# A change to a kernel

A Trainium2 kernel in raw Bass. Each change is traced through the code before it is run; then its result is given, and at the end why.

## The inputs

From the reference program:

~~~python
D_MODEL = 1024
BATCH = 1
SEQ = 256
DEPTH = 4
N_MIXERS = 3
FOX_HEADS = 16
FOX_HEAD_DIM = D_MODEL // FOX_HEADS
Q_BLOCK = 128
S5_GROUP = 16
S5_GROUPS = D_MODEL // S5_GROUP
S5_STATE = 64
SCAN_CHUNK = 128
POOL_WINDOWS = (2, 4, 8, 16)
POOL_GROUP = D_MODEL // len(POOL_WINDOWS)
D_FF = ((8 * D_MODEL + 3 * 256 - 1) // (3 * 256)) * 256
DN_ALPHA = (2.0 * DEPTH) ** 0.25
DN_BETA = (8.0 * DEPTH) ** -0.25
LN_EPS = 1e-5
N_FOX = (DEPTH + 2) // 3
N_S5 = (DEPTH + 1) // 3
N_POOL = DEPTH // 3
kernel_name = "fox_s5_pool_interleaved_deepnorm"
_drawn_inputs = setup_inputs
def setup_inputs(seed: int = 0) -> dict:
    key = jax.random.key(seed)
    ks = jax.random.split(key, 32)
    f32 = jnp.float32
    def nrm(k, shape, sc):
        return jax.random.normal(k, shape, f32) * sc
    d = D_MODEL
    a_im_base = math.pi * jnp.arange(S5_STATE, dtype=f32)
    return {
        "x": nrm(ks[0], (BATCH, SEQ, d), 1.0),
        "ln_g": 1.0 + nrm(ks[1], (DEPTH, 2, d), 0.02),
        "ln_b": nrm(ks[2], (DEPTH, 2, d), 0.02),
        "fox_w_qkv": nrm(ks[3], (N_FOX, d, 3 * d), d ** -0.5),
        "fox_w_f": nrm(ks[4], (N_FOX, d, FOX_HEADS), 0.1 * d ** -0.5),
        "fox_b_f": jax.random.uniform(ks[5], (N_FOX, FOX_HEADS), f32, 1.0, 6.0),
        "fox_w_o": nrm(ks[6], (N_FOX, d, d), DN_BETA * d ** -0.5),
        "s5_w_in": nrm(ks[7], (N_S5, d, d), d ** -0.5),
        "s5_a_re": -0.5 + nrm(ks[8], (N_S5, S5_GROUPS, S5_STATE), 0.01),
        "s5_a_im": a_im_base + nrm(ks[9], (N_S5, S5_GROUPS, S5_STATE), 0.01),
        "s5_log_dt": jax.random.uniform(ks[10], (N_S5, S5_GROUPS), f32, math.log(1e-3), math.log(1e-1)),
        "s5_b_re": nrm(ks[11], (N_S5, S5_GROUPS, S5_STATE, S5_GROUP), (2 * S5_GROUP) ** -0.5),
        "s5_b_im": nrm(ks[12], (N_S5, S5_GROUPS, S5_STATE, S5_GROUP), (2 * S5_GROUP) ** -0.5),
        "s5_c_re": nrm(ks[13], (N_S5, S5_GROUPS, S5_GROUP, S5_STATE), S5_STATE ** -0.5),
        "s5_c_im": nrm(ks[14], (N_S5, S5_GROUPS, S5_GROUP, S5_STATE), S5_STATE ** -0.5),
        "s5_d": nrm(ks[15], (N_S5, d), 1.0),
        "s5_w_glu": nrm(ks[16], (N_S5, d, 2 * d), DN_BETA * d ** -0.5),
        "s5_b_glu": nrm(ks[17], (N_S5, 2 * d), 0.02),
        "pool_w_in": nrm(ks[18], (N_POOL, d, d), d ** -0.5),
        "pool_w_grp": nrm(ks[19], (N_POOL, len(POOL_WINDOWS), POOL_GROUP, POOL_GROUP), POOL_GROUP ** -0.5),
        "pool_scale": 1.0 + nrm(ks[20], (N_POOL, d), 0.02),
        "pool_w_out": nrm(ks[21], (N_POOL, d, d), DN_BETA * d ** -0.5),
        "ffn_w1": nrm(ks[22], (DEPTH, d, D_FF), d ** -0.5),
        "ffn_w3": nrm(ks[23], (DEPTH, d, D_FF), d ** -0.5),
        "ffn_w2": nrm(ks[24], (DEPTH, D_FF, d), DN_BETA * D_FF ** -0.5),
    }
def setup_inputs(seed=0):
    import zlib
    import numpy as np
    out = dict(_drawn_inputs(seed))
    spreads = {}
    factors = {'fox_w_f': 37.087,
     's5_a_re': 64.0,
     's5_a_im': 64.0,
     's5_log_dt': 64.0,
     's5_b_re': 64.0,
     's5_b_im': 64.0,
     's5_c_re': 64.0,
     's5_c_im': 64.0,
     's5_b_glu': 28.294,
     'pool_scale': 76.324}
    for name, (base, spread) in spreads.items():
        noise = np.random.default_rng([zlib.crc32(name.encode()), seed]).standard_normal(out[name].shape)
        drawn = base * np.exp(spread * noise) if base else spread * noise
        out[name] = __import__('jax').numpy.asarray(drawn.astype(out[name].dtype))
    for name, factor in factors.items():
        out[name] = (out[name] * factor).astype(out[name].dtype)
    return out
~~~

## The kernel

This version passes the check below. Parts that the changes do not touch are left out, as marked.

~~~python
from contextlib import ExitStack
import numpy as np
import concourse.bass as bass
from concourse import mybir
F32 = mybir.dt.float32
F32R = mybir.dt.float32r
I32 = mybir.dt.int32
ALU = mybir.AluOpType
ACT = mybir.ActivationFunctionType
AX_X = mybir.AxisListType.X
P = 128
SEQ = 256
D = 1024
KC = D // P
TM = SEQ // P
HALF = 512
# ... lines 17 to 19 left out
HEADS, HD = 16, 64
PAIRS = HEADS // 2
GROUPS, GC, ST = 64, 16, 64
STEP = P // GC
NBLK = SEQ // STEP
# ... lines 25 to 28 left out
RAW = 6
SPL = 3
# ... lines 31 to 36 left out
C_ID = 0
# ... lines 38 to 45 left out
C_N = C_INV + 4 * 16
# ... lines 47 to 65 left out
def build(nc, t, layers=DEPTH, last_ffn=True):
    starts = []
    at = 0
# ... lines 69 to 71 left out
    n_tiles = at
    n_ln = 2 * layers
    with ExitStack() as ctx:
        def sb(name, shape, dt=F32):
            return ctx.enter_context(nc.sbuf_tensor(name, shape, dt))
        def sem(name):
            return ctx.enter_context(nc.semaphore(name))
        bank = [ctx.enter_context(nc.psum_tensor(f"bank{i}", [P, HALF], F32)) for i in range(8)]
        cst = sb("cst", [P, C_N])
        raw = sb("raw", [P, RAW, D])
        whi = sb("whi", [P, SPL, D], F32R)
        wlo = sb("wlo", [P, SPL, D], F32R)
        x_tm = sb("x_tm", [P, TM, D])
        with ExitStack() as inner:
            xhi = inner.enter_context(nc.sbuf_tensor("xhi", [P, KC, SEQ], F32R))
            xlo = inner.enter_context(nc.sbuf_tensor("xlo", [P, KC, SEQ], F32R))
# ... lines 88 to 95 stand in the diff
        std = sb("std", [P, TM, 1])
        rstd = sb("rstd", [P, TM, 1])
        nmr = sb("nmr", [P, 1])
        slot = [sb(f"slot{i}", [P, 2 * D]) for i in range(5)]
        smx = sb("smx", [P, 2, 8])
        wf = sb("wf", [P, 2, KC, HEADS])
        bf = sb("bf", [HEADS, 2])
        prm = sb("prm", [P, 3, GROUPS])
        dcol = sb("dcol", [P, 16])
        lam = sb("lam", [P, 2, STEP, GROUPS])
        pscale = sb("pscale", [P, KC])
        mag8 = sb("mag8", [P, GROUPS])
        turn = sb("turn", [P, GROUPS])
        def overlay(*specs):
            with ExitStack() as inner:
                return [inner.enter_context(nc.sbuf_tensor(n, s, d)) for n, s, d in specs]
        KQ = HD + HEADS
        ohi, olo = overlay(("ohi", [P, KC, SEQ], F32R), ("olo", [P, KC, SEQ], F32R))
        cosT, sinT = overlay(("cosT", [P, GROUPS, NBLK], F32), ("sinT", [P, GROUPS, NBLK], F32))
        sb("held", [P, 2 * KC * SEQ])
        qa, ka, vt, sc, pT, zg, ones = overlay(
            ("qa", [KQ, HEADS, SEQ], F32), ("ka", [KQ, HEADS, SEQ], F32), ("vt", [P, TM, D], F32),
# ... lines 118 to 127 stand in the diff
        raw_landed = [sem(f"raw_landed{i}") for i in range(RAW)]
        w_hi, w_lo, w_used = sem("w_hi"), sem("w_lo"), sem("w_used")
        small_landed = sem("small_landed")
        later_landed, x_landed, bglu_landed = sem("later_landed"), sem("x_landed"), sem("bglu_landed")
        ones_set = sem("ones_set")
        sub_done = sem("sub_done")
        var_ready, std_ready, rstd_ready = sem("var_ready"), sem("std_ready"), sem("rstd_ready")
        xn_ready = [sem("xn0_ready"), sem("xn1_ready")]
        xval_ready = [sem("xval_dve"), sem("xval_act")]
        xnT_ready, xhi_ready, xT_ready = sem("xnT_ready"), sem("xhi_ready"), sem("xT_ready")
        gb_landed, x_ready = sem("gb_landed"), sem("x_ready")
        silu_ready = sem("silu_ready")
        h_ready, hhi_ready, hlo_ready = sem("h_ready"), sem("hhi_ready"), sem("hlo_ready")
        dve_own, act_own, pool_own = sem("dve_own"), sem("act_own"), sem("pool_own")
        stored = sem("stored")
        gate_ps, gate_z, gate_l, ka_rows, qa_rows = sem("gate_ps"), sem("gate_z"), sem("gate_l"), sem("ka_rows"), sem("qa_rows")
        v_sb, q_sb, k_sb = sem("v_sb"), sem("q_sb"), sem("k_sb")
        s_ps, s_sb, e_sb, p_sb = sem("s_ps"), sem("s_sb"), sem("e_sb"), sem("p_sb")
        pT_ps, pT_sb, o_ps, ohi_sb, olo_sb = sem("pT_ps"), sem("pT_sb"), sem("o_ps"), sem("ohi_sb"), sem("olo_sb")
        prm_act, prm_dve = sem("prm_act"), sem("prm_dve")
        lam_ready, zz_ready, bc_scaled, b0_copied, turns = sem("lam_ready"), sem("zz_ready"), sem("bc_scaled"), sem("b0_copied"), sem("turns")
        wb_ps, bt_sb, bt_made, m_ps, m_sb, m_d, m_st, zero_st, tables = (
# ... lines 150 to 156 stand in the diff
        pads_zero = sem("pads_zero")
        pu_sb, pm_sb, phi_sb, plo_sb = sem("pu_sb"), sem("pm_sb"), sem("phi_sb"), sem("plo_sb")
        pg_ps, zhi_sb, zlo_sb = sem("pg_ps"), sem("zhi_sb"), sem("zlo_sb")
        ident = cst[:, C_ID:C_ID + P]
        sgn = cst[:, C_SGN:C_SGN + 1]
        nsgn = cst[:, C_NSGN:C_NSGN + 1]
        def g3(s, a=0, n=GROUPS, w=NBLK):
            return slot[s][:, a:a + n * w].rearrange("p (g n) -> p g n", g=n)
        u_tm = slot[0][:, :].rearrange("p (m d) -> p m d", m=TM)
# ... lines 166 to 178 stand in the diff
        FIRST = [(cst[:, :], t["consts"]), (ln_col[:, :, :, :], t["ln_col"]), (wf[:, :, :, :], t["wf"]), (bf[:, :], t["bf"]),
                 (prm[:, :, :], t["s5_prm"])]
        LATER = [(dcol[:, :], t["s5_dcol"]), (slot[1][:, :], t["s5_B"]), (slot[3][:, :], t["s5_C"]),
                 (pscale[:, :], t["pool_scale"])]
        ctx.enter_context(nc.allow_low_precision(reason="float32r halves of float32 values"))
        block = ctx.enter_context(nc.Block())
        @block.sync
        def _(sp):
            sp.dma_start(x_tm[:, :, :], t["x"].rearrange("(m p) d -> p m d", m=TM)).then_inc(x_landed, 16)
            for dst, src in FIRST:
                sp.dma_start(dst, src).then_inc(small_landed, 16)
            for c in range(RAW):
                sp.dma_start(raw[:, c, :], t["w"][c]).then_inc(raw_landed[c], 16)
# ... lines 192 to 218 stand in the diff
            if layers > 1:
                nc.gpsimd.memset(slot[2][:, 0:D], 0.0).then_inc(pool_own, 1)
                pool.wait_ge(pool_own, 1)
                for k in range(8):
                    pool.dma_start(t["toep"][:, k * D:(k + 1) * D], slot[2][:, 0:D]).then_inc(zero_st, 16)
                pool.wait_ge(zero_st, 16 * 8)
            own = [1 if layers > 1 else 0]
            def step(ins):
                own[0] += 1
                ins.then_inc(pool_own, 1)
                pool.wait_ge(pool_own, own[0])
# ... lines 230 to 238 left out
            def s5_parameters():
                G = GROUPS
# ... lines 241 to 324 left out
        def _(act):
            nxt = [0]
            own = [0]
            def step(ins):
                own[0] += 1
                ins.then_inc(act_own, 1)
                act.wait_ge(act_own, own[0])
# ... lines 332 to 336 left out
            def hi_to(c):
                while nxt[0] <= min(c, n_tiles - 1):
                    hi(nxt[0])
                    nxt[0] += 1
            def ln(n, ahead):
# ... lines 342 to 352 left out
                for b in range(4):
                    if b % 2:
                        act.wait_ge(xnT_ready, 4 * (n + 1) + b + 1)
                        for q in range(2):
                            cols = slice(q * SEQ, (q + 1) * SEQ)
# ... lines 358 to 408 left out
            def fox(l, f):
# ... lines 410 to 419 left out
                for j in range(2):
                    act.wait_ge(w_used, T0 + KC)
                    nc.scalar.copy(vt[:, 0, j * HALF:(j + 1) * HALF], bank[j][:, :]).then_inc(v_sb, 1)
                E1 = PAIRS * f
                E2 = HEADS * f
                for j in range(PAIRS + 2):
# ... lines 426 to 428 left out
                    if j < PAIRS:
                        act.wait_ge(w_used, tq + 1)
                        for s in range(2):
                            nc.scalar.copy(qa[0:HD, 2 * j + s, :], bank[4][s * HD:(s + 1) * HD, 0:SEQ]).then_inc(q_sb, 1)
                        hi_to(tq + 3)
                    if j >= 2:
                        for s in range(2):
# ... lines 436 to 438 left out
                            nc.scalar.copy(pT[:, s, :], bank[s][:, 0:3 * P]).then_inc(pT_sb, 1)
                    if 1 <= j <= PAIRS:
                        for s in range(2):
                            act.wait_ge(s_sb, E2 + 2 * (j - 1) + s + 1)
                            nc.scalar.activation(sc[:, s, 0:P], sc[:, s, 0:P], ACT.Exp, scale=0.125,
                                                 bias=smx[:, s, 2:3], accum_out=smx[:, s, 4:5])
                            nc.scalar.activation(sc[:, s, P:3 * P], sc[:, s, P:3 * P], ACT.Exp, scale=0.125,
                                                 bias=smx[:, s, 3:4], accum_out=smx[:, s, 5:6]).then_inc(e_sb, 1)
                    if j >= 2:
                        act.wait_ge(o_ps, E1 + j - 1)
                        nc.scalar.copy(ohi[:, j - 2, :], bank[2 + j % 2][:, 0:SEQ]).then_inc(ohi_sb, 1)
                for c in range(KC - 1):
# ... lines 451 to 485 stand in the diff
                    for m in range(TM):
                        if m == 0:
                            act.wait_ge(glu_ps, j + 1)
                        else:
                            act.wait_ge(w_used, T0 + KC + (j + 1) * KC)
                        nc.scalar.activation(slot[1][:, (2 * j + m) * HALF:(2 * j + m + 1) * HALF], bank[4 - 4 * j + 2 * m + 1][:, :], ACT.Sigmoid).then_inc(sig_sb, 1)
            def poolmix(l):
                T0 = starts[l]
                act.wait_ge(later_landed, 16 * len(LATER))
                act.wait_ge(pads_zero, 1)
                for c in range(KC):
                    hi_to(T0 + c + 2)
                    act.wait_ge(w_used, T0 + c + 1)
                    if c >= 2:
                        act.wait_ge(pm_sb, c - 1)
                    nc.scalar.copy(ub[c % 2][:, PADT:], bank[c % 2][:, 0:SEQ]).then_inc(pu_sb, 1)
                    if c >= 1:
                        act.wait_ge(pm_sb, c)
                        nc.scalar.copy(ohi[:, c - 1, :], slot[3][:, ((c - 1) % 2) * SEQ:((c - 1) % 2 + 1) * SEQ]).then_inc(phi_sb, 1)
                act.wait_ge(pm_sb, KC)
                nc.scalar.copy(ohi[:, KC - 1, :], slot[3][:, ((KC - 1) % 2) * SEQ:((KC - 1) % 2 + 1) * SEQ]).then_inc(phi_sb, 1)
                for c in range(2):
                    hi_to(T0 + KC + c + 2)
                    for e in range(4):
# ... lines 510 to 512 left out
                        else:
                            act.wait_ge(w_used, T0 + KC + c + 1)
                        nc.scalar.activation(xhi[:, q, :], bank[4 + q % 4][:, 0:SEQ], ACT.Copy, scale=pscale[:, q:q + 1]).then_inc(zhi_sb, 1)
# ... lines 516 to 540 left out
        def _(dve):
# ... lines 542 to 544 left out
            def step(ins):
                own[0] += 1
                ins.then_inc(dve_own, 1)
                dve.wait_ge(dve_own, own[0])
# ... lines 549 to 556 left out
            def lo_to(c):
                while nxt[0] <= min(c, n_tiles - 1):
                    lo(nxt[0])
                    nxt[0] += 1
            def residual(n, m, j, src):
                if n > 0 and j == 0:
                    dve.wait_ge(x_ready, TM * (n - 1) + m + 1)
                cols = slice(j * HALF, (j + 1) * HALF)
                step(V.scalar_tensor_tensor(res[:, m, cols], x_tm[:, m, cols], ALPHA, src, ALU.mult, ALU.add))
                return V.bn_stats(stats[:, m, j, :], res[:, m, cols])
            def x_affine(n, i):
                m, part = i // 2, i % 2
                if part == 0:
                    dve.wait_ge(gb_landed, 32 * (n + 1))
                    dve.wait_ge(xn_ready[m], n + 1)
                    mark(V.tensor_tensor(x_tm[:, m, :], res[:, m, :], gb[:, 0, :], ALU.mult))
                else:
                    marked()
                    V.tensor_tensor(x_tm[:, m, :], x_tm[:, m, :], gb[:, 1, :], ALU.add).then_inc(x_ready, 1)
# ... lines 576 to 578 left out
            def ln(n, ahead, last_tile=None, glu=None):
# ... lines 580 to 614 left out
                for b in (0, 2):
# ... lines 616 to 618 left out
                    else:
                        for q in range(2):
                            cols = slice(q * SEQ, (q + 1) * SEQ)
# ... lines 622 to 800 left out
            def s5_tables(i):
# ... lines 802 to 817 left out
                if i < 3 * blocks:
# ... lines 819 to 822 left out
                    if part == 2:
                        TT(BTs[:, gs, 0:7, :], BTs[:, gs, 0:7, :], tW, ALU.add).then_inc(bt_made, 1)
                else:
                    if part == 0:
                        if b * nb >= 48:
                            dve.wait_ge(turns, 1)
# ... lines 829 to 836 left out
                            mark(ins)
            def s5_diagonal():
                tD = slot[4][:, 0:SEQ].rearrange("p (g c) -> p g c", g=16)
                dve.wait_ge(tables, 1)
                mark(V.tensor_tensor(tD, dcol[:, :].unsqueeze(2).to_broadcast([P, 16, GC]),
                                     cst[:, C_ID16:C_ID16 + GC].unsqueeze(1).to_broadcast([P, 16, GC]), ALU.mult))
                dve.wait_ge(m_sb, 4)
                marked()
                mark(V.tensor_tensor(Msb[0][:, :, 0:GC], Msb[0][:, :, 0:GC], tD[:, 0:8, :], ALU.add))
                marked()
                V.tensor_tensor(Msb[1][:, :, 0:GC], Msb[1][:, :, 0:GC], tD[:, 8:16, :], ALU.add).then_inc(m_d, 1)
# ... lines 848 to 902 stand in the diff
                    step(V.tensor_tensor(slot[3][:, q], bank[4 - 4 * j + 2 * m][:, :], slot[1][:, q], ALU.mult))
                    return slot[3][:, q]
                for j in range(2):
                    for c in range(KC):
                        lo_to(min(T0 + KC + j * KC + c + 2, T0 + T_S5))
                    for m in range(TM):
                        if j == 0:
                            residual(n, m, 0, glu(m, 0))
                return glu
            def poolmix(l):
                T0 = starts[l]
# ... lines 914 to 955 left out
            for l in range(layers):
                kind = MIXERS[l]
                glu = None
# ... lines 959 to 961 left out
                elif kind == "s5":
                    glu = s5(l, n)
# ... lines 964 to 971 left out
        def _(pe):
            mm = nc.tensor.matmul
            def x_split(n, kc):
                if n is not None and kc % 2 == 0:
                    pe.wait_ge(xT_ready, 4 * n + kc // 2 + 1)
# ... lines 977 to 987 left out
            def tm(c, a_hi, a_lo, banks, first, last, done=None):
                s = c % SPL
                for m in range(TM):
                    cols = slice(m * P, (m + 1) * P)
                    for j in range(2):
                        mm(banks[2 * m + j][:, :], a_hi[:, cols], whi[:, s, j * HALF:(j + 1) * HALF], start=first, stop=False)
                    for j in range(2):
                        mm(banks[2 * m + j][:, :], a_hi[:, cols], wlo[:, s, j * HALF:(j + 1) * HALF], start=False, stop=False)
                    for j in range(2):
                        ins = mm(banks[2 * m + j][:, :], a_lo[:, cols], whi[:, s, j * HALF:(j + 1) * HALF], start=False, stop=last)
                    if done is not None:
                        done(m, ins)
                return ins
            def tm_end(acts, ready):
                ready(0)
                for i, b in ((0, 0), (0, 1), (1, 0), (1, 1), (0, 2), (1, 2), (0, 3), (1, 3)):
# ... lines 1004 to 1007 left out
                    cols, half = slice(m * P, (m + 1) * P), slice(b % 2 * HALF, (b % 2 + 1) * HALF)
# ... lines 1009 to 1015 left out
            def used(ins):
                ins.then_inc(w_used, 1)
# ... lines 1018 to 1088 left out
            def fox(l, f, n):
# ... lines 1090 to 1104 left out
                for j in range(PAIRS + 2):
# ... lines 1106 to 1127 left out
                    if 1 <= j <= PAIRS:
# ... lines 1129 to 1133 left out
                        for s in range(2):
# ... lines 1135 to 1138 left out
                            mm(bank[6 + s][:, P:3 * P], qa[:, h, P:SEQ], ka[:, h, :], start=True, stop=True).then_inc(s_ps, 1)
                    if j >= 2:
# ... lines 1141 to 1143 left out
                        for s in range(2):
                            h = 2 * (j - 2) + s
                            pe.wait_ge(pT_sb, E2 + h + 1)
                            dst = slice(s * HD, (s + 1) * HD)
                            mm(o[dst, 0:SEQ], vt[:, 0, h * HD:(h + 1) * HD], pT[:, s, 0:SEQ], start=True, stop=False)
                            ins = mm(o[dst, P:SEQ], vt[:, 1, h * HD:(h + 1) * HD], pT[:, s, SEQ:3 * P], start=False, stop=True)
                        ins.then_inc(o_ps, 1)
                T1 = T0 + KC + 2 * PAIRS
                pe.wait_ge(olo_sb, E1 + PAIRS)
                for c in range(KC - 2):
                    pe.wait_ge(w_lo, T1 + c + 1)
                    used(tm(T1 + c, ohi[:, c, :], olo[:, c, :], bank[0:4], c == 0, False))
                tm_end([(T1 + c, ohi[:, c, :], olo[:, c, :]) for c in (KC - 2, KC - 1)],
# ... lines 1157 to 1182 stand in the diff
                                                  cst[32 * j:32 * j + 32, C_ID + 32 * j:C_ID + 32 * j + 32])
                    ins.then_inc(uT_ps, 1)
# ... lines 1185 to 1269 stand in the diff
                    pe.wait_ge(w_lo, T0 + c + 1)
                    if c >= 2:
                        pe.wait_ge(pu_sb, c - 1)
                    ins = fm(T0 + c, bank[c % 2][:, 0:SEQ], xhi, xlo, n=n if c == 0 else None)
                    used(ins)
                T1 = T0 + KC
                for c in range(2):
                    pe.wait_ge(w_lo, T1 + c + 1)
                    for gl in range(2):
                        gi = 2 * c + gl
                        pe.wait_ge(plo_sb, 2 * gi + 2)
# ... lines 1281 to 1292 left out
                for c in range(KC - 2):
                    pe.wait_ge(w_lo, T2 + c + 1)
                    used(tm(T2 + c, xhi[:, c, :], xlo[:, c, :], bank[0:4], c == 0, False))
                tm_end([(T2 + c, xhi[:, c, :], xlo[:, c, :]) for c in (KC - 2, KC - 1)],
                       lambda i: pe.wait_ge(w_lo, T2 + KC - 2 + i + 1))
# ... lines 1298 to 1316 left out
def _pack(w):
    tiles = []
    def fm(a, c):
        tiles.append(a[:, c * P:(c + 1) * P].reshape(KC, P, P).transpose(1, 0, 2).reshape(P, D))
    def tm(a, kc):
        tiles.append(a[kc * P:(kc + 1) * P, :])
# ... lines 1323 to 1398 left out
~~~

## The check

Each version is built for the chip and then run in the instruction-level simulator with its race detector on. The run must end, and the outputs must be finite and agree with the reference within bounds. A version can fail by a data race, a semaphore race, a deadlock, NaN or inf, wrong values, a read of memory that it has not written, or a refusal by the build. The simulator fills memory that was never written with NaN and refuses most reads of bytes that still belong to an earlier tile.

## Change 1, to the kernel above

~~~diff
--- before.py
+++ after.py
@@ -88,8 +88,10 @@
         toepA = sb("toepA", [P, GROUPS // 2, P])
         silu = sb("silu", [P, SEQ])
         hval = sb("hval", [P, SEQ])
-        hhi = sb("hhi", [P, 2, SEQ], F32R)
-        hlo = sb("hlo", [P, 2, SEQ], F32R)
+        with ExitStack() as inner:
+            hhi = inner.enter_context(nc.sbuf_tensor("hhi", [P, 2, SEQ], F32R))
+            hlo = inner.enter_context(nc.sbuf_tensor("hlo", [P, 2, SEQ], F32R))
+        turn_sb = sb("turn_sb", [P, 2, HALF])
         ln_col = sb("ln_col", [P, 2, 2 * DEPTH, KC])
         stats = sb("stats", [P, TM, 2, 6])
         mv = sb("mv", [P, TM, 2])
@@ -118,10 +120,11 @@
             ("sc", [P, 2, 3 * P], F32), ("pT", [P, 2, 3 * P], F32), ("zg", [HEADS, 4, SEQ], F32), ("ones", [HEADS, SEQ], F32))
         BT = sb("BT", [P, GROUPS, P])
         CT = sb("CT", [P, GROUPS, STEP, GC])
-        ones_row = BT[0:1, 48, :]
-        bglu = BT[0:1, 32:48, :].rearrange("p g n -> p (g n)")
+        ones_row = prm[0:1, 0:2, :].rearrange("p a g -> p (a g)")
+        bglu = BT[0:1, 48:64, :].rearrange("p g n -> p (g n)")
+        dec = BT[:, 0:16, :].rearrange("p g n -> p (g n)")
         def toep_of(g):
-            return toepA[:, g, :] if g < GROUPS // 2 else BT[:, g - GROUPS // 2, :]
+            return toepA[:, g, :] if g < GROUPS // 2 else BT[:, g - GROUPS // 4, :]
         res = slot[0][:, :].rearrange("p (m d) -> p m d", m=TM)
         xval = slot[4][:, :].rearrange("p (b c) -> p b c", b=4)
         gb = slot[2][:, :].rearrange("p (k d) -> p k d", k=2)
@@ -150,7 +153,8 @@
             sem(n) for n in ("wb_ps", "bt_sb", "bt_made", "m_ps", "m_sb", "m_d", "m_st", "zero_st", "tables"))
         u_ps, ug0_sb, ug1_sb = sem("u_ps"), sem("ug0_sb"), sem("ug1_sb")
         tp_ld = [sem(f"tp_ld{j}") for j in range(4)]
-        u0_sb, u1_sb, u2_ld, uT_ps, uT_sb = sem("u0_sb"), sem("u1_sb"), sem("u2_ld"), sem("uT_ps"), sem("uT_sb")
+        u0_sb, u1_sb, uT_ps, uT_sb = sem("u0_sb"), sem("u1_sb"), sem("uT_ps"), sem("uT_sb")
+        u2_ld = [sem("u2_ld0"), sem("u2_ld1")]
         st_ps, st_sb, sw_ps, rot_sb, g_sb, gw_ps, hs_sb = (sem(n) for n in ("st_ps", "st_sb", "sw_ps", "rot_sb", "g_sb", "gw_ps", "hs_sb"))
         y_ps, y_sb, yT_ps, yhi_sb, ylo_sb = (sem(n) for n in ("y_ps", "y_sb", "yT_ps", "yhi_sb", "ylo_sb"))
         glu_ps, sig_sb = sem("glu_ps"), sem("sig_sb")
@@ -166,13 +170,17 @@
         U2 = slot[4][:, :].rearrange("p (s c) -> p s c", s=STEP)
         Msb = [slot[3][:, D:2 * D].rearrange("p (g n) -> p g n", g=8), lam[:, :, :, :].rearrange("p i d g -> p (i d g)").rearrange("p (g n) -> p g n", g=8)]
         U2s = slot[4][:, :].rearrange("p (s g c) -> p g s c", s=STEP, g=16)
-        Ug = slot[0][:, :].rearrange("p (g x) -> p g x", g=16)
-        Ugs = slot[0][:, :].rearrange("p (g s c) -> p g s c", g=16, s=STEP)
-        Ust, Ssb, rot = g3(2), g3(3), g3(4)
+        Ug = slot[1][:, :].rearrange("p (g x) -> p g x", g=16)
+        Ugs = slot[1][:, :].rearrange("p (g s c) -> p g s c", g=16, s=STEP)
+        Ust, Ssb, Hs = g3(2), g3(3), g3(1)
+        rotq, tmpq = turn_sb[:, 0, :], turn_sb[:, 1, :]
+        rot3, tmp3 = (v.rearrange("p (g n) -> p g n", g=16) for v in (rotq, tmpq))
         BA, BB = (slot[1][:, i * D:(i + 1) * D].rearrange("p (g c) -> p g c", g=GROUPS) for i in range(2))
         CA, CB = (slot[3][:, i * D:(i + 1) * D].rearrange("p (g c) -> p g c", g=GROUPS) for i in range(2))
-        ys2 = slot[3][:, :].rearrange("p (s d) -> p s d", s=STEP)
+        ys2 = slot[4][:, :].rearrange("p (s d) -> p s d", s=STEP)
         turn_t = CT[:, 48:64, :, :].rearrange("p (h g) s c -> p h (g s c)", h=2)
+        ybank = [bank[4], bank[5], bank[0], bank[1]]
+        ytbank = bank[4:8] + bank[0:4]
         BTs = BT[:, :, :].rearrange("p g (s c) -> p g s c", s=STEP)
         PADT = 16
         ub = [slot[1][:, i * 272:(i + 1) * 272] for i in range(6)]
@@ -192,27 +200,36 @@
             for dst, src in LATER:
                 sp.dma_start(dst, src).then_inc(later_landed, 16)
             def toep_load(j):
-                dst = toepA[:, 16 * j:16 * j + 16, :] if j < 2 else BT[:, 16 * (j - 2):16 * (j - 2) + 16, :]
+                dst = toepA[:, 16 * j:16 * j + 16, :] if j < 2 else BT[:, 16 * (j - 1):16 * (j - 1) + 16, :]
                 sp.dma_start(dst, t["toep"][:, j * 2 * D:(j + 1) * 2 * D].rearrange("p (g n) -> p g n", g=16)).then_inc(tp_ld[j], 16)
-            def s5_moves(T0):
-                for h in range(2):
-                    sp.wait_ge(u1_sb, h + 1)
-                    for j in (2 * h, 2 * h + 1):
-                        sp.dma_start(U2[32 * j + 16:32 * j + 32, :, :], u_tm[:, 1, 256 * j:256 * j + 256]).then_inc(u2_ld, 16)
+            def u_moves(h):
+                sp.wait_ge(u1_sb, h + 1)
+                for j in (2 * h, 2 * h + 1):
+                    sp.dma_start(U2[32 * j + 16:32 * j + 32, :, :], u_tm[:, 1, 256 * j:256 * j + 256]).then_inc(u2_ld[h], 16)
+            def toep_moves(T0):
                 sp.wait_ge(m_st, 16 * 64)
                 sp.wait_ge(w_used, T0 + KC)
                 toep_load(0)
                 toep_load(1)
                 for j in (2, 3):
-                    sp.wait_ge(st_ps, j - 1)
+                    sp.wait_ge(st_ps, j)
                     toep_load(j)
                 sp.wait_ge(st_ps, 4)
                 sp.dma_start(bglu, t["b_glu"]).then_inc(bglu_landed, 16)
+            T1 = starts[1] if layers > 1 else n_tiles
             for c in range(RAW, n_tiles):
                 sp.wait_ge(w_lo, c - RAW + 1)
-                sp.dma_start(raw[:, c % RAW, :], t["w"][c]).then_inc(raw_landed[c % RAW], 16)
-                if layers > 1 and c == starts[1] + KC + RAW - 1:
-                    s5_moves(starts[1])
+                if T1 <= c < T1 + KC:
+                    h, k = (c - T1) // 4, T1 + 2 * ((c - T1) % 4)
+                    sp.dma_start(raw[:, c % RAW, :].rearrange("p (k d) -> p k d", k=2),
+                                 t["w"][k:k + 2, :, h * HALF:(h + 1) * HALF].rearrange("k p d -> p k d")).then_inc(raw_landed[c % RAW], 16)
+                else:
+                    sp.dma_start(raw[:, c % RAW, :], t["w"][c]).then_inc(raw_landed[c % RAW], 16)
+                if c == T1 + 4 + RAW:
+                    u_moves(0)
+                if c == T1 + KC + RAW - 1:
+                    u_moves(1)
+                    toep_moves(T1)
         @block.gpsimd
         def _(pool):
             pool.wait_ge(small_landed, 16 * len(FIRST))
@@ -451,35 +468,60 @@
                     hi_to(T0 + KC + 2 * PAIRS + c + 2)
             def s5(l):
                 T0 = starts[l]
-                for c in range(KC):
-                    hi_to(T0 + c + 2)
-                act.wait_ge(x_ready, TM * 2 * l)
-                for j in range(2):
-                    act.wait_ge(u_ps, 2 * j + 1)
-                    nc.scalar.copy(u_tm[:, 0, j * HALF:(j + 1) * HALF], bank[j][:, :]).then_inc(u0_sb, 1)
-                    act.wait_ge(u0_sb, j + 1)
-                    for i in (2 * j, 2 * j + 1):
-                        act.dma_start(U2[32 * i:32 * i + 16, :, :], u_tm[:, 0, 256 * i:256 * i + 256]).then_inc(u2_ld, 16)
-                hi_to(T0 + KC + 2)
-                act.wait_ge(u2_ld, 16 * 8)
-                nc.scalar.copy(Ugs[:, 0:8, :, :], U2s[:, 0:8, :, :]).then_inc(ug0_sb, 1)
-                nc.scalar.preload_act_table(ACT.Gelu_apprx_tanh)
-                for j in range(4):
+                def u_out(h):
+                    act.wait_ge(u_ps, h + 1)
+                    nc.scalar.copy(u_tm[:, 0, h * HALF:(h + 1) * HALF], bank[2 * h][:, :]).then_inc(u0_sb, 1)
+                    act.wait_ge(u0_sb, h + 1)
+                    for j in (2 * h, 2 * h + 1):
+                        act.dma_start(U2[32 * j:32 * j + 16, :, :], u_tm[:, 0, 256 * j:256 * j + 256]).then_inc(u2_ld[h], 16)
+                def u_grouped(h):
+                    act.wait_ge(u2_ld[h], 16 * 4)
+                    q = slice(64 * h, 64 * h + 64)
+                    nc.scalar.copy(Ugs[q, 0:8, :, :], U2s[q, 0:8, :, :]).then_inc(ug0_sb, 1)
+                def u_turned(j):
                     act.wait_ge(uT_ps, j + 1)
                     nc.scalar.copy(Ust[:, 16 * j:16 * j + 16, :], bank[4 + j][:, :].rearrange("p (g n) -> p g n", g=16)).then_inc(uT_sb, 1)
-                act.wait_ge(m_st, 16 * 64)
-                for j in range(4):
+                def states(j):
                     act.wait_ge(st_ps, j + 1)
                     nc.scalar.copy(Ssb[:, 16 * j:16 * j + 16, :], bank[j][:, :].rearrange("p (g n) -> p g n", g=16)).then_inc(st_sb, 1)
-                ys = slot[3][:, :].rearrange("p (s g c) -> p g s c", s=STEP, g=16)
-                for b in range(4):
+                ys = ys2.rearrange("p s (g c) -> p g s c", g=16)
+                def gelu(b):
                     act.wait_ge(y_ps, b + 1)
-                    nc.scalar.activation(ys[:, 4 * b:4 * b + 4, :, :], bank[b][:, :].rearrange("p (g s c) -> p g s c", g=4, s=STEP), ACT.Gelu_apprx_tanh).then_inc(y_sb, 1)
+                    nc.scalar.activation(ys[:, 4 * b:4 * b + 4, :, :], ybank[b][:, :].rearrange("p (g s c) -> p g s c", g=4, s=STEP), ACT.Gelu_apprx_tanh).then_inc(y_sb, 1)
+                def y_hi(b):
+                    act.wait_ge(yT_ps, b + 1)
+                    nc.scalar.copy(ohi[:, b, :].rearrange("p (n s) -> p n s", s=STEP),
+                                   ytbank[b][:, 0:SEQ].rearrange("p (s n) -> p n s", s=STEP)).then_inc(yhi_sb, 1)
+                hi_to(T0 + 5)
+                act.wait_ge(x_ready, TM * 2 * l)
+                u_out(0)
+                hi_to(T0 + 7)
+                u_grouped(0)
+                hi_to(T0 + 8)
+                u_turned(0)
+                u_turned(1)
+                hi_to(T0 + 9)
+                u_out(1)
+                hi_to(T0 + 10)
+                nc.scalar.preload_act_table(ACT.Gelu_apprx_tanh)
+                states(0)
+                states(1)
+                u_grouped(1)
+                u_turned(2)
+                u_turned(3)
+                act.wait_ge(m_st, 16 * 64)
+                states(2)
+                states(3)
+                gelu(0)
+                gelu(1)
+                for b in range(0, 4):
+                    y_hi(b)
+                gelu(2)
+                gelu(3)
+                hi_to(T0 + KC + 4)
+                for b in range(4, 8):
+                    y_hi(b)
                 nc.scalar.preload_act_table(ACT.Sigmoid)
-                for b in range(4):
-                    act.wait_ge(yT_ps, b + 1)
-                    nc.scalar.copy(ohi[:, 2 * b:2 * b + 2, :].rearrange("p k (n s) -> p k n s", s=STEP),
-                                   bank[b][:, :].rearrange("p (k s n) -> p k n s", k=2, s=STEP)).then_inc(yhi_sb, 1)
                 for j in range(2):
                     for c in range(KC):
                         hi_to(min(T0 + KC + j * KC + c + 2, T0 + T_S5))
@@ -848,55 +890,66 @@
             def s5(l, n):
                 T0 = starts[l]
                 G = GROUPS
-                for c in range(KC):
-                    lo_to(T0 + c + 2)
-                    if c < 4:
-                        x_affine(n - 1, c)
-                dve.wait_ge(x_ready, TM * 2 * l)
-                for j in range(2):
-                    if j == 0:
-                        dve.wait_ge(u_ps, 2)
-                    else:
-                        dve.wait_ge(w_used, T0 + KC)
-                    V.tensor_copy(u_tm[:, 1, j * HALF:(j + 1) * HALF], bank[2 + j][:, :]).then_inc(u1_sb, 1)
-                dve.wait_ge(m_ps, 4)
-                dec = g3(1)
-                step(V.tensor_copy(dec, mag8[:, :].unsqueeze(2).to_broadcast([P, G, NBLK])))
-                step(V.memset(dec[:, :, 0:1], 0.0))
-                lo_to(T0 + KC + 2)
-                dve.wait_ge(u2_ld, 16 * 8)
-                V.tensor_copy(Ugs[:, 8:16, :, :], U2s[:, 8:16, :, :]).then_inc(ug1_sb, 1)
-                tmp0 = g3(0)
-                Hs = g3(1)
+                def u_out(h):
+                    dve.wait_ge(w_used, T0 + 4 * h + 4)
+                    V.tensor_copy(u_tm[:, 1, h * HALF:(h + 1) * HALF], bank[2 * h + 1][:, :]).then_inc(u1_sb, 1)
+                def u_grouped(h):
+                    dve.wait_ge(u2_ld[h], 16 * 4)
+                    q = slice(64 * h, 64 * h + 64)
+                    V.tensor_copy(Ugs[q, 8:16, :, :], U2s[q, 8:16, :, :]).then_inc(ug1_sb, 1)
                 def turned(j):
                     q = slice(16 * j, 16 * j + 16)
                     c = slice(HALF * j, HALF * (j + 1))
                     dve.wait_ge(st_sb, j + 1)
-                    step(V.tensor_tensor(rot[:, q, :], Ssb[:, q, :], cosT[:, q, :], ALU.mult))
+                    step(V.tensor_tensor(rot3, Ssb[:, q, :], cosT[:, q, :], ALU.mult))
                     dve.wait_ge(sw_ps, j + 1)
-                    step(V.tensor_tensor(tmp0[:, q, :], bank[4 + j][:, :].rearrange("p (g n) -> p g n", g=16), sinT[:, q, :], ALU.mult))
-                    step(V.tensor_tensor(rot[:, q, :], rot[:, q, :], tmp0[:, q, :], ALU.subtract))
-                    V.tensor_tensor_scan(slot[3][:, c], slot[1][:, c], slot[4][:, c], 0.0, ALU.mult, ALU.add).then_inc(g_sb, 1)
+                    step(V.tensor_tensor(tmp3, bank[j][:, :].rearrange("p (g n) -> p g n", g=16), sinT[:, q, :], ALU.mult))
+                    step(V.tensor_tensor(rotq, rotq, tmpq, ALU.subtract))
+                    V.tensor_tensor_scan(slot[3][:, c], dec[:, c], rotq, 0.0, ALU.mult, ALU.add).then_inc(g_sb, 1)
+                    dve.wait_ge(g_sb, j + 1)
                 def turned_back(j):
                     q = slice(16 * j, 16 * j + 16)
-                    dve.wait_ge(g_sb, j + 1)
+                    dve.wait_ge(uT_ps, 4)
                     mark(V.memset(Hs[:, q, 0:1], 0.0))
-                    step(V.tensor_tensor(rot[:, q, :], Ssb[:, q, :], cosT[:, q, :], ALU.mult))
+                    step(V.tensor_tensor(rot3, Ssb[:, q, :], cosT[:, q, :], ALU.mult))
                     dve.wait_ge(gw_ps, j + 1)
-                    step(V.tensor_tensor(tmp0[:, q, :], bank[4 + j][:, :].rearrange("p (g n) -> p g n", g=16), sinT[:, q, :], ALU.mult))
-                    V.tensor_tensor(Hs[:, q, 1:NBLK], rot[:, q, 0:NBLK - 1], tmp0[:, q, 0:NBLK - 1], ALU.add).then_inc(hs_sb, 1)
+                    step(V.tensor_tensor(tmp3, bank[j][:, :].rearrange("p (g n) -> p g n", g=16), sinT[:, q, :], ALU.mult))
+                    V.tensor_tensor(Hs[:, q, 1:NBLK], rot3[:, :, 0:NBLK - 1], tmp3[:, :, 0:NBLK - 1], ALU.add).then_inc(hs_sb, 1)
+                    dve.wait_ge(hs_sb, j + 1)
+                def y_lo(b):
+                    dve.wait_ge(yhi_sb, b + 1)
+                    V.tensor_tensor(olo[:, b, :].rearrange("p (n s) -> p n s", s=STEP),
+                                    ytbank[b][:, 0:SEQ].rearrange("p (s n) -> p n s", s=STEP),
+                                    ohi[:, b, :].rearrange("p (n s) -> p n s", s=STEP).bitcast(F32), ALU.subtract).then_inc(ylo_sb, 1)
+                for c in range(4):
+                    lo_to(T0 + c + 2)
+                    x_affine(n - 1, c)
+                dve.wait_ge(x_ready, TM * 2 * l)
+                u_out(0)
+                lo_to(T0 + 7)
+                u_grouped(0)
+                lo_to(T0 + 8)
+                u_out(1)
+                lo_to(T0 + 10)
+                V.memset(ones_row, 1.0).then_inc(ones_set, 1)
+                dve.wait_ge(st_ps, 1)
+                dec3 = dec.rearrange("p (g n) -> p g n", g=G)
+                step(V.tensor_copy(dec3, mag8[:, :].unsqueeze(2).to_broadcast([P, G, NBLK])))
+                step(V.memset(dec3[:, :, 0:1], 0.0))
+                u_grouped(1)
                 turned(0)
-                for j in range(1, 4):
-                    turned(j)
-                    turned_back(j - 1)
+                turned(1)
+                turned_back(0)
+                turned_back(1)
+                turned(2)
+                turned(3)
+                turned_back(2)
                 turned_back(3)
-                dve.wait_ge(st_ps, 4)
-                V.memset(ones_row, 1.0).then_inc(ones_set, 1)
-                for b in range(4):
-                    dve.wait_ge(yhi_sb, b + 1)
-                    V.tensor_tensor(olo[:, 2 * b:2 * b + 2, :].rearrange("p k (n s) -> p k n s", s=STEP),
-                                    bank[b][:, :].rearrange("p (k s n) -> p k n s", k=2, s=STEP),
-                                    ohi[:, 2 * b:2 * b + 2, :].rearrange("p k (n s) -> p k n s", s=STEP).bitcast(F32), ALU.subtract).then_inc(ylo_sb, 1)
+                for b in range(0, 4):
+                    y_lo(b)
+                lo_to(T0 + KC + 4)
+                for b in range(4, 8):
+                    y_lo(b)
                 def glu(m, j):
                     dve.wait_ge(sig_sb, 2 * j + m + 1)
                     q = slice((2 * j + m) * HALF, (2 * j + m + 1) * HALF)
@@ -1157,26 +1210,22 @@
                        lambda i: pe.wait_ge(w_lo, T1 + KC - 2 + i + 1))
             def s5(l, n):
                 T0 = starts[l]
-                for c in range(KC - 2):
-                    pe.wait_ge(w_lo, T0 + c + 1)
-                    x_split(n, c)
-                    used(tm(T0 + c, xhi[:, c, :], xlo[:, c, :], bank[0:4], c == 0, False))
-                x_split(n, KC - 2)
-                pe.wait_ge(w_lo, T0 + KC)
-                for b in (0, 2, 1, 3):
-                    for c in (KC - 2, KC - 1):
-                        sl, cols, half = (T0 + c) % SPL, slice(b // 2 * P, (b // 2 + 1) * P), slice(b % 2 * HALF, (b % 2 + 1) * HALF)
-                        mm(bank[b][:, :], xhi[:, c, cols], whi[:, sl, half], start=False, stop=False)
-                        mm(bank[b][:, :], xhi[:, c, cols], wlo[:, sl, half], start=False, stop=False)
-                        ins = mm(bank[b][:, :], xlo[:, c, cols], whi[:, sl, half], start=False, stop=c == KC - 1)
-                        if b == 3:
-                            used(ins)
-                    if b != 3:
-                        ins.then_inc(u_ps, 1)
-                pe.wait_ge(turns, 1)
-                pe.wait_ge(ug0_sb, 1)
-                pe.wait_ge(ug1_sb, 1)
-                for j in range(4):
+                def u_tile(i):
+                    pe.wait_ge(w_lo, T0 + i + 1)
+                    h, s = i // 4, (T0 + i) % SPL
+                    ks = [(m, k) for k in range(2) for m in range(TM)] if i % 4 < 3 else [(m, k) for m in range(TM) for k in range(2)]
+                    for m, k in ks:
+                        kc = 2 * (i % 4) + k
+                        if h == 0 and m == 0:
+                            x_split(n, kc)
+                        cols, half, dst = slice(m * P, (m + 1) * P), slice(k * HALF, (k + 1) * HALF), bank[2 * h + m][:, :]
+                        mm(dst, xhi[:, kc, cols], whi[:, s, half], start=(kc == 0), stop=False)
+                        mm(dst, xhi[:, kc, cols], wlo[:, s, half], start=False, stop=False)
+                        ins = mm(dst, xlo[:, kc, cols], whi[:, s, half], start=False, stop=(kc == KC - 1))
+                        if (m, kc) == (0, KC - 1):
+                            ins.then_inc(u_ps, 1)
+                    used(ins)
+                def u_turned(j):
                     for g in range(16):
                         ins = nc.tensor.transpose(bank[4 + j][:, g * NBLK:(g + 1) * NBLK],
                                                   Ug[32 * j:32 * j + 32, g, :],
@@ -1185,85 +1234,100 @@
                 perm = cst[:, C_PERM:C_PERM + P]
                 def states(j):
                     pe.wait_ge(uT_sb, j + 1)
-                    pe.wait_ge(u0_sb, 2)
-                    pe.wait_ge(u1_sb, 2)
+                    if j % 2 == 0:
+                        pe.wait_ge(u0_sb, j // 2 + 1)
+                    else:
+                        pe.wait_ge(u1_sb, j // 2 + 1)
                     for g in range(16):
                         ins = mm(bank[j][:, g * NBLK:(g + 1) * NBLK], BT[:, 16 * j + g, :], Ust[:, 16 * j + g, :], start=True, stop=True)
                     ins.then_inc(st_ps, 1)
                 def swapped(j):
                     pe.wait_ge(st_sb, j + 1)
-                    mm(bank[4 + j][:, :], perm, slot[3][:, j * HALF:(j + 1) * HALF], start=True, stop=True).then_inc(sw_ps, 1)
+                    mm(bank[j][:, :], perm, slot[3][:, j * HALF:(j + 1) * HALF], start=True, stop=True).then_inc(sw_ps, 1)
                 def swapped_back(j):
                     pe.wait_ge(g_sb, j + 1)
-                    mm(bank[4 + j][:, :], perm, slot[3][:, j * HALF:(j + 1) * HALF], start=True, stop=True).then_inc(gw_ps, 1)
-                def y_at(g):
-                    j, b, q = g // 16, g % 16 // 4, g % 4
-                    return bank[b][32 * j:32 * j + 32, q * P:(q + 1) * P], (0, 32 * j)
-                def within(b):
-                    for q in range(4):
-                        for j in range(4):
-                            g = 16 * j + 4 * b + q
-                            dst, pos = y_at(g)
-                            mm(dst, Ust[:, g, :], toep_of(g), start=(q == 0), stop=False, tile_position=pos, skip_group_check=True)
+                    mm(bank[j][:, :], perm, slot[3][:, j * HALF:(j + 1) * HALF], start=True, stop=True).then_inc(gw_ps, 1)
+                def y_at(h, e, q):
+                    return [(32 * h + 8 * p + 4 * e + q, ybank[2 * h + e][32 * p:32 * p + 32, q * P:(q + 1) * P], (0, 32 * p)) for p in range(4)]
+                def within(h):
+                    for j in (2 * h, 2 * h + 1):
+                        pe.wait_ge(tp_ld[j], 16)
+                    for e in range(2):
+                        for q in range(4):
+                            for g, dst, pos in y_at(h, e, q):
+                                mm(dst, Ust[:, g, :], toep_of(g), start=(q == 0), stop=False, tile_position=pos, skip_group_check=True)
+                def across(h):
+                    pe.wait_ge(hs_sb, 2 * h + 2)
+                    for e in range(2):
+                        for q in range(4):
+                            for g, dst, pos in y_at(h, e, q):
+                                ins = mm(dst, Hs[:, g, :], CT[:, g, :, :].rearrange("p d c -> p (d c)"),
+                                         start=False, stop=True, tile_position=pos, skip_group_check=True)
+                        ins.then_inc(y_ps, 1)
+                def y_turned(h):
+                    pe.wait_ge(y_sb, 2 * h + 2)
+                    for s in range(STEP):
+                        for p in range(4):
+                            ins = nc.tensor.transpose(ytbank[4 * h + p][:, s * NBLK:(s + 1) * NBLK],
+                                                      ys2[32 * p:32 * p + 32, s, h * P:(h + 1) * P],
+                                                      cst[32 * p:32 * p + 32, C_ID + 32 * p:C_ID + 32 * p + 32])
+                            if s == STEP - 1:
+                                ins.then_inc(yT_ps, 1)
+                T1 = T0 + KC
+                def bias(j, first):
+                    for b in range(4):
+                        v = b % 2
+                        mm(bank[4 - 4 * j + b][:, :], ones_row, bglu[:, v * D + j * HALF:v * D + (j + 1) * HALF], start=first, stop=False)
+                def glu(j, c):
+                    pe.wait_ge(w_lo, T1 + j * KC + c + 1)
+                    def done(m, ins):
+                        if m == 0:
+                            ins.then_inc(glu_ps, 1)
+                    used(tm(T1 + j * KC + c, ohi[:, c, :], olo[:, c, :], bank[4 - 4 * j:8 - 4 * j], j == 0 and c == 0, c == KC - 1,
+                            done if c == KC - 1 else None))
+                for i in range(7):
+                    u_tile(i)
+                pe.wait_ge(ug0_sb, 1)
+                pe.wait_ge(ug1_sb, 1)
+                u_turned(0)
+                u_turned(1)
+                u_tile(7)
                 states(0)
                 states(1)
                 swapped(0)
+                swapped(1)
+                pe.wait_ge(ug0_sb, 2)
+                pe.wait_ge(ug1_sb, 2)
+                u_turned(2)
+                u_turned(3)
+                swapped_back(0)
                 states(2)
-                swapped(1)
+                swapped_back(1)
                 states(3)
                 swapped(2)
-                swapped_back(0)
+                within(0)
+                across(0)
                 swapped(3)
-                swapped_back(1)
-                pe.wait_ge(st_sb, 4)
-                for j in range(4):
-                    pe.wait_ge(tp_ld[j], 16)
-                within(0)
+                swapped_back(2)
+                y_turned(0)
+                swapped_back(3)
                 within(1)
-                swapped_back(2)
-                within(2)
-                within(3)
-                swapped_back(3)
-                pe.wait_ge(hs_sb, 4)
-                for b in range(4):
-                    for q in range(4):
-                        for j in range(4):
-                            g = 16 * j + 4 * b + q
-                            dst, pos = y_at(g)
-                            ins = mm(dst, slot[1][:, g * NBLK:(g + 1) * NBLK], CT[:, g, :, :].rearrange("p d c -> p (d c)"),
-                                     start=False, stop=True, tile_position=pos, skip_group_check=True)
-                    ins.then_inc(y_ps, 1)
-                def bias(j, b):
-                    v = b % 2
-                    mm(bank[4 - 4 * j + b][:, :], ones_row, bglu[:, v * D + j * HALF:v * D + (j + 1) * HALF], start=True, stop=False)
+                across(1)
+                pe.wait_ge(ylo_sb, 4)
+                glu(0, 0)
+                glu(0, 1)
+                y_turned(1)
+                glu(0, 2)
+                glu(0, 3)
                 pe.wait_ge(ones_set, 1)
                 pe.wait_ge(bglu_landed, 16)
-                for b in range(4):
-                    bias(0, b)
-                pe.wait_ge(y_sb, 4)
-                for h in range(2):
-                    for s in range(STEP):
-                        for j in range(4):
-                            ins = nc.tensor.transpose(bank[j][:, h * SEQ + s * NBLK:h * SEQ + (s + 1) * NBLK],
-                                                      ys2[32 * j:32 * j + 32, s, h * P:(h + 1) * P],
-                                                      cst[32 * j:32 * j + 32, C_ID + 32 * j:C_ID + 32 * j + 32])
-                            if h == 1 and s == STEP - 1:
-                                ins.then_inc(yT_ps, 1)
-                T1 = T0 + KC
-                for j in range(2):
-                    banks = bank[4 - 4 * j:8 - 4 * j]
-                    if j == 1:
-                        for b in range(4):
-                            bias(1, b)
-                    for c in range(KC):
-                        pe.wait_ge(w_lo, T1 + j * KC + c + 1)
-                        if j == 0 and c % 2 == 0:
-                            pe.wait_ge(ylo_sb, c // 2 + 1)
-                        def done(m, ins):
-                            if m == 0:
-                                ins.then_inc(glu_ps, 1)
-                        ins = tm(T1 + j * KC + c, ohi[:, c, :], olo[:, c, :], banks, False, c == KC - 1, done if c == KC - 1 else None)
-                        used(ins)
+                bias(0, False)
+                pe.wait_ge(ylo_sb, KC)
+                for c in range(4, KC):
+                    glu(0, c)
+                bias(1, True)
+                for c in range(KC):
+                    glu(1, c)
             def poolmix(l, n):
                 T0 = starts[l]
                 for c in range(KC):
~~~

### Trace

1. Hunks in order.
 - `hhi`/`hlo` go in an inner stack that closes; `turn_sb` [128,2,512] follows.
 - `ones_row` moves to `prm`, `bglu` to BT 48:64, `dec` is BT 0:16, the upper Toeplitz groups move to BT 16:48.
 - `u2_ld` becomes two semaphores.
 - `Ug` and `Hs` are slot 1, `ys2` is slot 4; `ybank` = banks 4,5,0,1; `ytbank` = 4..7,0..3.
 - SP loads the w_in tiles as (half, two kc) and issues `u_moves(0)`, `u_moves(1)`, `toep_moves`.
 - ACT, DVE and PE `s5` are rewritten as half-by-half pipelines.

2. Space and aliasing. `hhi`+`hlo` are 2·2·256 = 1024 fp32 per partition and `turn_sb` is 2·512 = 1024, so nothing grows. Is `turn_sb` written while `hhi` is still read? DVE first writes it in `turned(0)`, after `dve.wait_ge(st_ps, 1)`. PE's earlier FFN matmuls precede `states(0)`, and per the Trainium skill's TensorE page matmuls complete in program order. The next FFN's ACT writes follow `y_ps`, hence `hs_sb` 4. Closed.

3. Weight tiles. For c = T0+5: h = 1, k = T0+2, so the tile holds kc 2,3, columns 512:1024. `u_tile(5)` has h = 1, kc = 2·1+k, `half` = k·512. They agree; c = T0 and c = T0+7 (h=1, kc 6,7) agree too. `start=(kc == 0)` comes once per bank 2h+m. `u_ps` fires at (m,kc) = (0,7) in both halves, giving 1 and 2. In the fourth tile the order puts both m=0 products first, so bank 2h is finished there; DVE waits `w_used` T0+4h+4 for bank 2h+1.

4. U2 and the early DMA. Slot 4 also holds `xval`. Could `U2` land while `xval` is in use? The first DMA follows `u_ps` 1, which follows `x_split` for every kc of h=0, hence `xT_ready` 4n+4. On SP it follows `u1_sb` 1. Per half there are two ACT and two SP DMAs: 64 increments, and the wait is 16·4. The Trainium skill's DMA page says only the full increment shows that data has landed, and the full sum is awaited, on a separate semaphore per half.

5. Start-up progress. ACT `hi_to(T0+5)` presumably wants `w_used` T0+3 for the SPL = 3 slots; DVE has issued `lo_to(T0+2)`, so PE can run tiles 0..2. `u_moves(0)` sits after raw tile T0+10, which needs `w_lo` T0+5, met by `lo_to(T0+5)`. PE runs seven tiles before `ug0_sb`; they need `w_lo` T0+7, supplied by `lo_to(T0+7)` before `u_grouped(0)`. `u_tile(7)` needs T0+8, also supplied. ACT `hi(T0+9)` needs `w_used` T0+7, exactly the seven tiles. `u_moves(1)` is after T0+13, needing `w_lo` T0+8. No cycle.

6. Slot 1. `Ug` is written there where BA/BB lay, and the old `m_ps` wait is gone. ACT has waited for `x_ready` and `u_ps`; DVE runs `s5_diagonal` (which waits `m_sb` 4) in its own order. The placement of those calls is left out. PE's M matmuls are not in the printed `s5`, so they come before it in PE order. `Hs` overwrites `Ug`: `dve.wait_ge(uT_ps, 4)` stands first in `turned_back`. Holds.

7. BT reuse. `dec` (0:16) is written after `st_ps` 1, when `states(0)` has read 0..15. Toeplitz j=2 goes to 16:32 after `st_ps` 2, j=3 to 32:48 after 3, `bglu` to 48:64 after 4. `toep_of(32)` = BT 16 and `toep_of(63)` = BT 47. `toepA` lies where xhi/xlo lay and waits `w_used` T0+8. SP stalls for `st_ps` 4, but tiles through T0+13 are already queued. Ranges are disjoint at all times.

8. PSUM. `states(j)` writes bank j after `u0_sb`/`u1_sb`: 1,1,2,2 for banks 0,1,2,3, the right copier each time. `swapped(j)` follows `st_sb` j+1, `swapped_back(j)` follows `g_sb` j+1, after DVE's read. `within(0)` uses banks 4,5, released by `uT_sb` 1,2. `y_turned(0)` uses 4..7: `y_sb` 2 plus `uT_sb` 3,4 from `states(2)`, `states(3)`. `within(1)` uses banks 0,1, released by `hs_sb` 2 in `across(0)`. `y_turned(1)` uses 0..3: `y_sb` 4 and `hs_sb` 4. `glu(0,0)` starts banks 4..7 after `ylo_sb` 4, and `bias(1, True)` starts 0..3 after `ylo_sb` 8. The four row tiles of `y_turned` go to four different banks, as the Trainium skill's PSUM page demands.

9. Accumulation flags. `within` has start at q == 0 for each bank × quadrant. The PSUM page says that clears the bits of the whole bank in that quadrant; q = 1..3 then overwrite clear columns and `across` adds. `bias(0, False)` adds in mid-group onto set bits; `glu(1, 0)` has first = False after the bias started it. Sound.

10. Does `ohi`/`olo` destroy `cosT`/`sinT`, which share their address? `ohi[:, 0:4]` covers elements 0..1023, cosT groups 0..31. ACT `y_hi(0)` needs `yT_ps` 1, after `across(0)`'s `hs_sb` 2, so j = 0,1 are finished. Groups 32..63 are still needed by `turned_back(2)` and `(3)`; `y_hi(4)` needs `y_sb` 4, hence `hs_sb` 4. The halves match exactly.

11. Group mapping. Group 32h+8p+4e+q lies at bank `ybank[2h+e]`, partitions 32p, and gelu puts it at column group 8h+4e+q of `ys2`. `y_turned(h)` block p gives channels 512h+128p: chunk 4h+p, `ytbank[4h+p]`, read by `y_hi(4h+p)`. gelu overwrites U2 after `y_ps`, which follows `ug1_sb` 2.

12. Middle loop. DVE: turned 0,1, back 0,1, turned 2,3, back 2,3. `turned_back(0)` needs `uT_ps` 4 and `gw_ps` 1; PE gives both after `g_sb` 1. `turned(3)` needs `sw_ps` 4, after `across(0)` with `hs_sb` 2, already made. `y_turned(0)` needs gelu 0,1, behind ACT `states(3)`, which PE issued earlier. `lo_to(T0+12)` needs `w_used` T0+10, supplied by `glu(0,1)`, which needs only `w_lo` T0+10 and `ylo_sb` 4. Single `rotq`/`tmpq` buffers are protected by the waits on `g_sb`, `hs_sb` and `step`.

13. Smaller points. `ones_row` is 128 contiguous floats on partition 0, set on DVE before `ones_set`; the last readers of `prm` are left out, but the tables made from `lam`, with their wait on `turns`, precede on DVE. The dropped PE wait on `turns` is still covered by DVE's own wait in `s5_tables`. The wait behind the `gb` load into slot 2 is left out; printed lines give no fault there.

14. Forecast: the riskiest access is the early `y_hi`/`y_lo` over the cos/sin tables, closed by `pe.wait_ge(hs_sb, 2 * h + 2)`. No fault was found; residual doubt rests on hidden waits for slot 2 and `prm`.

Verdict before the run: it passes the check (chance of passing: 79 in 100).

### Result

The version passed the check. It also gave the right result on a Trainium2 chip.

## Why change 1 passed

A near version failed with a data race:

~~~text
PsumBankConflict: PSUM bank conflict (core 0): PE WRITE(bank4) and the earlier PE WRITE(bank4) both use PSUM bank 4, partitions 0-31, and nothing orders them: the earlier instruction is PE instruction #2552 and engine PE is only synchronized with PE instructions through #2549. PSUM collision: two Tensor Engine matmuls from different row tiles (stationary operands at SBUF partitions 0 and 32, tiling mode 32x128) write the same PSUM bank quadrant (partitions 0-127 and 0-127) without ordering. The PE array runs different row tiles of one tiling mode concurrently; on trn2 this is NRT error 1004 (PSUM_COLLISION) at 4 or more fp32 columns per matmul and silently wrong sums at 1-2 columns.
[cut]
~~~

From that version to this one (the hunks that bear on the fault; 3 others are left out):

~~~diff
--- before.py
+++ after.py
@@ -181,4 +181,5 @@
         turn_t = CT[:, 48:64, :, :].rearrange("p (h g) s c -> p h (g s c)", h=2)
         ybank = [bank[4], bank[5], bank[0], bank[1]]
+        ytbank = bank[4:8] + bank[0:4]
         BTs = BT[:, :, :].rearrange("p g (s c) -> p g s c", s=STEP)
         PADT = 16
@@ -490,6 +491,6 @@
                 def y_hi(b):
                     act.wait_ge(yT_ps, b + 1)
-                    nc.scalar.copy(ohi[:, 2 * b:2 * b + 2, :].rearrange("p k (n s) -> p k n s", s=STEP),
-                                   ybank[b][:, :].rearrange("p (k s n) -> p k n s", k=2, s=STEP)).then_inc(yhi_sb, 1)
+                    nc.scalar.copy(ohi[:, b, :].rearrange("p (n s) -> p n s", s=STEP),
+                                   ytbank[b][:, 0:SEQ].rearrange("p (s n) -> p n s", s=STEP)).then_inc(yhi_sb, 1)
                 hi_to(T0 + 5)
                 act.wait_ge(x_ready, TM * 2 * l)
@@ -918,7 +919,7 @@
                 def y_lo(b):
                     dve.wait_ge(yhi_sb, b + 1)
-                    V.tensor_tensor(olo[:, 2 * b:2 * b + 2, :].rearrange("p k (n s) -> p k n s", s=STEP),
-                                    ybank[b][:, :].rearrange("p (k s n) -> p k n s", k=2, s=STEP),
-                                    ohi[:, 2 * b:2 * b + 2, :].rearrange("p k (n s) -> p k n s", s=STEP).bitcast(F32), ALU.subtract).then_inc(ylo_sb, 1)
+                    V.tensor_tensor(olo[:, b, :].rearrange("p (n s) -> p n s", s=STEP),
+                                    ytbank[b][:, 0:SEQ].rearrange("p (s n) -> p n s", s=STEP),
+                                    ohi[:, b, :].rearrange("p (n s) -> p n s", s=STEP).bitcast(F32), ALU.subtract).then_inc(ylo_sb, 1)
                 for c in range(4):
                     lo_to(T0 + c + 2)
@@ -1268,8 +1269,8 @@
                     for s in range(STEP):
                         for p in range(4):
-                            ins = nc.tensor.transpose(ybank[2 * h + p // 2][:, p % 2 * SEQ + s * NBLK:p % 2 * SEQ + (s + 1) * NBLK],
+                            ins = nc.tensor.transpose(ytbank[4 * h + p][:, s * NBLK:(s + 1) * NBLK],
                                                       ys2[32 * p:32 * p + 32, s, h * P:(h + 1) * P],
                                                       cst[32 * p:32 * p + 32, C_ID + 32 * p:C_ID + 32 * p + 32])
-                            if s == STEP - 1 and p % 2 == 1:
+                            if s == STEP - 1:
                                 ins.then_inc(yT_ps, 1)
                 T1 = T0 + KC
@@ -1313,5 +1314,5 @@
                 within(1)
                 across(1)
-                pe.wait_ge(ylo_sb, 2)
+                pe.wait_ge(ylo_sb, 4)
                 glu(0, 0)
                 glu(0, 1)
~~~

The easiest place to break is `y_turned`. Its transposes take `ys2[32 * p:32 * p + 32, ...]`, so p = 0..3 are four row tiles of the array, issued back to back with no wait between them. The Trainium skill's PSUM page and the message give the same rule: two TensorE writes from different row tiles of one tiling mode into one bank and quadrant collide, and issue order does not protect them.

`ytbank = bank[4:8] + bank[0:4]` with `ytbank[4 * h + p]` keeps it right. For each h the four values of p get four banks: 4, 5, 6, 7 for h = 0 and 0, 1, 2, 3 for h = 1. Two writes to one bank then share a row tile.

The near version wrote `ybank[2 * h + p // 2]`. For h = 0, p = 0 and p = 1 both went to bank 4, at columns 0 and 256. The message fits that pair: two PE writes to bank 4, stationary operands at SBUF partitions 0 and 32. Separate columns do not help. The kernel before the change used `bank[j]`, also one bank per row tile.

The readers moved with the banks: `y_hi` and `y_lo` read `ytbank[b][:, 0:SEQ]`, and `glu(0, 0)` restarts banks 4 to 7 only after `ylo_sb` 4. On a chip the near version was not run.

The trace in hindsight. The forecast was right. Step 8 decided it: it noted that the four row tiles of `y_turned` go to four different banks, which is the point where the near version failed, and it traced who releases each bank before reuse. One clause of step 12 is false: PE does not give `uT_ps` 4 after `g_sb` 1, since `u_turned(3)` stands before the `g_sb` wait in `swapped_back(0)` and waits only for `ug0_sb` 2 and `ug1_sb` 2; only `gw_ps` 1 follows `g_sb` 1. The slip does not touch the verdict, because `uT_ps` 4 is still given with no wait on `turned_back(0)`. Step 5 rested on a guess, marked "presumably", about the slot wait inside `hi`. Steps 6 and 13 rested on left-out lines: where `s5_diagonal` is called, the last readers of `prm`, and the wait before `gb` is loaded into slot 2. The passing run settles those doubts for the simulator, and the chip's right result agrees.

To carry over. When per-partition-block transposes or matmuls are packed into fewer PSUM banks, list the bank for each 32-partition row tile: two row tiles of one tiling mode writing one bank and quadrant need an ordering wait, an explicit drain or separate banks, even at separate columns.
